# A change to a kernel

A Trainium2 kernel in raw Bass. Each change is traced through the code before it is run; then its result is given, and at the end why.

## The inputs

From the reference program:

~~~python
D_MODEL = 1024
BATCH = 1
SEQ = 512
DEPTH = 2
CHUNK = 64
Q_BLOCK = 128
D_MIX = D_MODEL
SSD_WIDTH = D_MIX // 2
SSD_HEAD_DIM = 64
SSD_HEADS = SSD_WIDTH // SSD_HEAD_DIM
SSD_GROUPS = 2
SSD_HPG = SSD_HEADS // SSD_GROUPS
SSD_STATE = 128
SSD_CONV = 4
SSD_CONV_DIM = SSD_WIDTH + 2 * SSD_GROUPS * SSD_STATE
SSD_IN = SSD_WIDTH + SSD_CONV_DIM + SSD_HEADS
FOX_WIDTH = D_MIX // 4
FOX_HEAD_DIM = 64
FOX_HEADS = FOX_WIDTH // FOX_HEAD_DIM
FOX_IN = 3 * FOX_WIDTH + FOX_HEADS
SCONV_WIDTH = D_MIX - SSD_WIDTH - FOX_WIDTH
SCONV_K = 3
SCONV_IN = 3 * SCONV_WIDTH
D_IN_PROJ = SSD_IN + FOX_IN + SCONV_IN
D_FF = 2816
ALPHA = (2 * DEPTH) ** 0.25
BETA = (8 * DEPTH) ** -0.25
LN_EPS = 1e-5
RMS_EPS = 1e-5
N_SUB = 3
_first_inputs = first_inputs
_narrow_inputs = first_inputs
GRID_W = 64
CTX_LEN = 256
N_MIXERS = 2
GQA_HEADS = 16
GQA_KV_HEADS = 4
GQA_GROUP = GQA_HEADS // GQA_KV_HEADS
GQA_HEAD_DIM = D_MODEL // GQA_HEADS
MLA_HEADS = 16
MLA_Q_RANK = (3 * D_MODEL) // 8
def setup_inputs(seed=0):
    out = dict(first_inputs(seed))
    for name, value in second_inputs(seed + 1).items():
        if name != "x":
            out[name + "_2"] = value
    return out
def setup_inputs(seed=0):
    import zlib
    import numpy as np
    out = dict(_drawn_inputs(seed))
    spreads = {}
    factors = {'fox_f_bias': 4.432,
     'ctx_2': 4.912,
     'gqa_q_norm_2': 8.0,
     'gqa_k_norm_2': 8.0,
     'mla_q_norm_2': 8.0,
     'mla_kv_norm_2': 8.0}
    for name, (base, spread) in spreads.items():
        noise = np.random.default_rng([zlib.crc32(name.encode()), seed]).standard_normal(out[name].shape)
        drawn = base * np.exp(spread * noise) if base else spread * noise
        out[name] = __import__('jax').numpy.asarray(drawn.astype(out[name].dtype))
    for name, factor in factors.items():
        out[name] = (out[name] * factor).astype(out[name].dtype)
    return out
~~~

## The kernel

This version passes the check below. Parts that the changes do not touch are left out, as marked.

~~~python
from contextlib import ExitStack
import concourse.bass as bass
from concourse import mybir
F32 = mybir.dt.float32
F32R = mybir.dt.float32r
ALU = mybir.AluOpType
ACT = mybir.ActivationFunctionType
AX_X = mybir.AxisListType.X
P = 128
D = 1024
DC = D // P
SEQ = 512
CTX = 256
KEYS = SEQ + CTX
# ... lines 15 to 21 left out
UNROLL = 4
# ... lines 23 to 25 left out
FOX_H, HD = 4, 64
XBC, Z, FQ, FK, CG, XIN, BG = 0, 8, 12, 14, 16, 18, 20
# ... lines 28 to 32 left out
QC, KVC = 3, 2
MOD = 24
# ... lines 35 to 39 left out
        self.ada, self.streams, self.src, self.row, self.dst = ada, streams, src, row, dst
        self.width = tpu * kc * out
        self.spu = 2 if ada else 1
        self.tiles = row if row else tpu
        self.events = 1 if evac == "gateup" else self.tiles
        self.nbuf = 4 if row or (self.tiles >= 2 and len(streams) == 1) else 2
def schedule(stop):
    both = ("lat", "ctx")
    s = [("ln", "in", "lat", LN_EPS), ("ada0",), ("mod", 0, "lat")]
    def lin(*a, **k):
# ... lines 50 to 79 left out
    for st in both:
# ... lines 81 to 86 left out
    for st in both:
# ... lines 88 to 112 left out
def number(sched):
# ... lines 114 to 118 left out
    events = 4
# ... lines 120 to 125 left out
    for item in sched:
# ... lines 127 to 144 left out
def steps(eng, lo, hi):
    full = (hi - lo) // UNROLL
    first = 0
    if full >= 2:
# ... lines 149 to 151 left out
        first = full * UNROLL
    for i in range(first, hi - lo):
        yield i // UNROLL, i % UNROLL, lo + i
def at(i, n=1):
    return bass.ds(i, n)
def param_table():
    cols, n = {}, 0
    def add(name, width):
# ... lines 160 to 183 left out
def build(nc, t_in, out, stop):
    sched = schedule(stop)
    unit_tiles, occupant, ada_done = number(sched)
    cols, n_params = param_table()
    with ExitStack() as ctx:
# ... lines 189 to 191 left out
        used = {}
        def place(name, shape, dt, offset):
            size = 4
            for d in shape[1:]:
                size *= d
            used[name] = (offset, offset + size)
            assert offset + size <= arena_bytes, (name, offset + size)
            return nc.alloc_sbuf_tensor_at(name, shape, dt, offset=base + offset)
        def after(*names):
            return (max(used[n][1] for n in names) + 31) // 32 * 32
        def sem(name):
            return ctx.enter_context(nc.semaphore(name))
# ... lines 204 to 210 left out
        ident = place("ident", [P, P], F32, after("par"))
        ones = place("ones", [P, P], F32, after("ident"))
        tri = place("tri", [P, P], F32, after("ones"))
        past = place("past", [P, 4, P], F32, after("tri"))
# ... lines 215 to 227 stand in the diff
        x_ctx = place("x_ctx", [P, DC, CTX], F32, ctx0)
        hc_hi = place("hc_hi", [P, DC, CTX], F32R, after("x_ctx"))
        hc_lo = place("hc_lo", [P, DC, CTX], F32R, after("hc_hi"))
        ones_r = place("ones_r", [P, P], F32R, arena_bytes - 4 * P)
        kept = place("kept", [P, 2 * MOD], F32, arena_bytes - 4 * P - 8 * MOD)
# ... lines 233 to 237 left out
        hidc_hi = place("hidc_hi", [P, G2, CTX], F32R, after("hid2_lo"))
        hidc_lo = place("hidc_lo", [P, G2, CTX], F32R, after("hidc_hi"))
        gate_t = place("gate_t", [P, 2, SEQ], F32, after("hid_lo"))
        val_t = place("val_t", [P, 2, SEQ], F32, after("gate_t"))
        relu_t = place("relu_t", [P, 2, KEYS], F32, after("hidc_lo"))
# ... lines 243 to 249 stand in the diff
        brow = place("brow", [P, 4, 2 * P], F32, after("xrow"))
        dtrow = place("dtrow", [P, 4, 12], F32, after("brow"))
        sp = {n: place(f"sp_{n}", [P, 4, 12], F32, after("dtrow") + 192 * i)
              for i, n in enumerate(["v", "n", "e", "d", "z", "z2", "p", "dt"])}
# ... lines 254 to 256 left out
        cacc = place("cacc", [P, 4, SEQ], F32, used["h_hi"][0])
        fcum = place("fcum", [P, 4, SEQ], F32, used["h_lo"][0])
# ... lines 259 to 314 left out
        mk_lo = place("mk_lo", [P, DC, KEYS], F32R, used["mk"][0])
        mv_lo = place("mv_lo", [P, 6, D], F32R, used["mv"][0])
        kpe_lo = place("kpe_lo", [P, KEYS], F32R, used["kpe"][0])
        mq_lo = place("mq_lo", [P, DC, SEQ], F32R, used["mq"][0])
        qpe_lo = place("qpe_lo", [P, 4, SEQ], F32R, used["qpe"][0])
        cqn_hi = place("cqn_hi", [P, QC, SEQ], F32R, ctx0)
        cqn_lo = place("cqn_lo", [P, QC, SEQ], F32R, after("cqn_hi"))
        ckvn_hi = place("ckvn_hi", [P, KVC, KEYS], F32R, after("cqn_lo"))
        ckvn_lo = place("ckvn_lo", [P, KVC, KEYS], F32R, after("ckvn_hi"))
        assert after("ckvn_lo") <= A
# ... lines 325 to 331 stand in the diff
        MODT = {"lat": mod_lat, "ctx": mod_ctx}
        NT = {"lat": SEQ, "ctx": CTX}
        COL0 = {"lat": 0, "ctx": SEQ}
        def pc(name, i=0, n=1):
            return par[:, cols[name][0] + i:cols[name][0] + i + n]
        def operand(ln, st):
            if ln.src == "hid":
                return HID[st] if ln.name.startswith("mlp") else (hid_hi, hid_lo)
            if ln.src == "ckvn":
                return ckvn_hi[:, :, COL0[st]:COL0[st] + NT[st]], ckvn_lo[:, :, COL0[st]:COL0[st] + NT[st]]
# ... lines 342 to 353 left out
            return tile % ln.nbuf + (2 if st == "ctx" else 0)
        s_par = sem("params_loaded")
        s_x = sem("x_loaded")
# ... lines 357 to 359 left out
        s_const = sem("constants_ready")
# ... lines 361 to 367 left out
        s_keep = sem("ada_sums_kept")
        s_evac = sem("tile_evacuated")
        s_gate = sem("gate_activated")
# ... lines 371 to 378 stand in the diff
        s_rstd = sem("ln_rstd")
        s_scal = sem("ln_scaled")
        s_aff = sem("ln_affine")
# ... lines 382 to 385 left out
        s_xa = sem("x_times_alpha")
# ... lines 387 to 474 left out
        for j, item in enumerate(sched):
            if (item[0] == "ln" and sched[j - 1][0] == "lin") or (item[0] == "mod" and sched[j - 1][0] == "ada0"):
                nxt = next((i for i in range(j, len(sched)) if sched[i][0] not in ("ln", "mod")), None)
                if nxt is not None and sched[nxt][0] == "lin":
                    early[j] = nxt
        class Walk:
            def __init__(self):
                self.ln = self.mod = self.mixer = 0
                self.hid = 0
                self.h_chunks = 0
                self.splits = 0
# ... lines 486 to 491 stand in the diff
        @block.sync
        def _(eng):
            eng.dma_start(par[:, :], t_in["params"]).then_inc(s_par, 16)
            eng.dma_start(swaps[:, :, :], t_in["swaps"]).then_inc(s_par, 16)
            eng.dma_start(x_lat[:, :, :], t_in["xT"].rearrange("(c p) t -> p c t", p=P)).then_inc(s_x, 16)
# ... lines 497 to 504 left out
            for item in sched:
# ... lines 506 to 534 left out
                if item[0] == "lin" and item[1].name == "mix_out_1":
                    ln = item[1]
                    eng.wait_ge(s_tile, ln.t0 + 1)
                    eng.dma_start(x_ctx[:, :, :], t_in["ctxT"].rearrange("(c p) t -> p c t", p=P)).then_inc(s_x, 16)
# ... lines 539 to 548 left out
            if stop:
                eng.wait_ge(s_xa, sum(DC for i in sched if i[0] == "mod"))
# ... lines 551 to 553 left out
        def _(eng):
            n = [0]
            def const(ins):
                ins.then_inc(s_const, 1)
                n[0] += 1
            const(eng.memset(ones[:, :], 1.0))
            const(eng.memset(ident[:, :], 0.0))
# ... lines 561 to 567 stand in the diff
            const(eng.affine_select(out=ident[:, :], in_=ident[:, :], compare_op=ALU.not_equal, fill=1.0, base=0,
                                    pattern=[[-1, P]], channel_multiplier=1))
            const(eng.affine_select(out=tri[:, :], in_=ones[:, :], compare_op=ALU.is_ge, fill=0.0, base=0,
                                    pattern=[[1, P]], channel_multiplier=-1))
            const(eng.affine_select(out=past[:, 3, :], in_=past[:, 3, :], compare_op=ALU.is_gt, fill=0.0, base=0,
                                    pattern=[[-1, P]], channel_multiplier=1))
            const(eng.affine_select(out=negmask[:, :], in_=negmask[:, :], compare_op=ALU.is_ge, fill=NEG, base=0,
                                    pattern=[[-1, P]], channel_multiplier=1))
            for b in range(2):
# ... lines 577 to 584 stand in the diff
                        eng.tensor_scalar(x[:, k, :], x[:, k, :], ALPHA, None, ALU.mult).then_inc(s_xa, 1)
                    w.mod += 1
                elif item[0] == "mixer":
                    b = 8 * w.mixer
                    eng.wait_ge(m_sp, NSP * (w.mixer + 1))
                    for it in range(8):
                        c, g = divmod(it, 2)
                        if it or w.mixer:
                            eng.wait_ge(m_pre, b + it)
# ... lines 594 to 600 stand in the diff
            eng.wait_ge(s_par, 32)
            eng.wait_ge(s_const, N_CONST)
            eng.activation(c_act[:, 0:DC], pc("c1", 0, DC), ACT.Silu).then_inc(s_cact, 1)
            eng.activation(c_act[:, DC:3 * DC], pc("c2", 0, 2 * DC), ACT.Silu).then_inc(s_cact, 1)
            eng.activation(ones_r[:, :], ones[:, :], ACT.Copy).then_inc(s_cact, 1)
# ... lines 606 to 615 left out
            def evacuate(ln, i, it, pos):
                if ln.evac == "gateup":
                    t = w.hid + i
                    eng.wait_ge(s_tile, i * 2 + (ln.t0 + 2))
                    eng.activation(gate_t[:, pos % 2, 0:SEQ], ps[:, tile_bank(ln, 2 * pos, "lat"), :], ACT.Silu)\
                       .then_inc(s_gate, 1)
                    eng.wait_ge(s_evac, i + (ln.e0 + 1))
                    eng.activation(hid_hi[:, at(i), :], val_t[:, pos % 2, 0:SEQ].unsqueeze(1), ACT.Copy)\
                       .then_inc(s_hidhi, 1)
                elif ln.evac == "relu2":
                    for q in range(2):
                        eng.wait_ge(s_tile, i * 2 + (ln.t0 + q + 1))
                        eng.wait_ge(s_hid, i * 2 + (w.hid + q - 1))
                        for st in ln.streams:
# ... lines 630 to 635 stand in the diff
                                               relu_t[:, q, COL0[st]:COL0[st] + NT[st]].unsqueeze(1), ACT.Copy)
                        a.then_inc(s_hidhi, 1)
            def linear(ln, following):
                lag = min(2, ln.n)
                for it, u, i in steps(eng, lag, ln.n):
                    eng.wait_ge(s_tile, (i - 2) * ln.tiles + (ln.t0 + ln.tiles))
                    round_weights(ln, i, it, lag + u)
                    evacuate(ln, i - 2, it, u)
                finish(ln, lag, following)
                if ln.evac in ("gateup", "relu2"):
# ... lines 646 to 656 stand in the diff
            def layer_norm(name, st, eps):
                x, n, nt = X[st], w.ln, NT[st] // P
                for k in range(DC):
                    eng.wait_ge(s_cent, DC * n + k + 1)
# ... lines 661 to 667 stand in the diff
                    eng.activation(x[:, k, :], x[:, k, :], ACT.Identity, bias=pc("ln_b_" + name, k),
                                   scale=pc("ln_g_" + name, k)).then_inc(s_aff, 1)
                w.ln += 1
            def modulate(m, st):
                hi = H[st][0]
                for k in range(DC):
                    eng.wait_ge(s_h32, DC * w.mod + k + 1)
                    eng.activation(hi[:, k, :], h32[:, k % 4, 0:NT[st]], ACT.Copy).then_inc(s_hhi, 1)
                w.mod += 1
                w.h_chunks += DC
            def mixer(l):
# ... lines 679 to 682 left out
                for p, pair in enumerate(PAIRS):
                    eng.wait_ge(m_conv, 32 * M + 8 * (p + 1))
                    for q, t in enumerate(pair):
                        eng.activation(proj[:, XBC + t, :], cacc[:, 2 * (p % 2) + q, :], ACT.Silu,
                                       bias=pc(f"conv_b_{l}", t)).then_inc(m_silu, 1)
# ... lines 688 to 726 left out
                for g in range(2):
                    eng.wait_ge(m_ms, 2 * M + g + 1)
                    eng.activation(ss[("am", "ab")[g]][:, :, :].rearrange("p a t -> p (a t)"), ps[:, g, :], ACT.Sqrt,
                                   scale=1.0 / 256, bias=eps_t[:, 1:2]).then_inc(m_sd, 1)
# ... lines 731 to 741 left out
            def norm_gqa():
                eng.wait_ge(s_evac, w.events)
# ... lines 744 to 753 left out
            def norm_mla():
                eng.wait_ge(s_evac, w.events)
                eng.wait_ge(s_xa, DC * w.mod)
# ... lines 757 to 776 left out
            def attention(kind):
                a = ATT[kind]
                eng.wait_ge(s_evac, w.events)
# ... lines 780 to 782 left out
                for run in map(lambda r: Run(*r), a["runs"]):
# ... lines 784 to 788 left out
                    for b in range(w.blocks, last + 1):
                        if b < last:
# ... lines 791 to 793 left out
                            eng.activation(a["prob"][:, b % RING, 0:run.nq], ps[:, B_PT + b % 2, 0:run.nq], ACT.Exp,
                                           scale=a["scale"]).then_inc(t_p, 1)
# ... lines 796 to 828 left out
        def _(eng):
            w = Walk()
            eng.wait_ge(s_const, N_CONST)
            eng.wait_ge(s_par, 32)
            def ada_sums(m, i, a, b):
                eng.wait_ge(s_ada, a + 1)
                nv = vectors(m)
                for q in range(2):
                    for v in range(nv):
                        mm = eng.matmul(ps[:, B_ADA, at(48 * m + v + (i * 2 + q) * nv)], ada_acc[:, b, v, q * P:(q + 1) * P],
                                        ones[:, 0:1], start=True, stop=True, skip_group_check=True)
                mm.then_inc(s_asum, 1)
# ... lines 841 to 844 left out
            def linear(ln):
                if ln.src in ("cqn", "ckvn"):
                    eng.wait_ge(s_hlo, w.h_chunks)
                def chunk_ready(n_st, k):
                    if ln.src == "hid":
                        eng.wait_ge(s_hid, w.hid - ln.kc + k + 1)
                    elif ln.src not in ("cqn", "ckvn"):
                        eng.wait_ge(s_hlo, w.h_chunks - DC * (len(ln.streams) - n_st) + k + 1)
                def main(u, i, first=False):
                    eng.wait_ge(s_wlo, i + (ln.g0 + 1))
                    slot = (ln.g0 + u) % 2
                    if first:
                        eng.wait_ge(s_evac, ln.e_first)
                    elif ln.evac == "gateup":
                        eng.wait_ge(s_evac, i + (ln.e0 - 1))
                    if ln.row:
                        toks = [(st, t) for st in ln.streams for t in range(NT[st] // P)]
                        for t, (st, tt) in enumerate(toks):
                            hi, lo = operand(ln, st)
                            if first and t:
                                eng.wait_ge(s_evac, ln.e0)
                            if t >= 4:
                                eng.wait_ge(s_evac, i * ln.row + (ln.e0 + t - 3))
                            elif ln.n > 1:
                                eng.wait_ge(s_evac, i * ln.row + (ln.e0 + 1 - ln.row + max(range(t, ln.row, 4))))
                            for k in range(ln.kc):
# ... lines 871 to 874 left out
                                mm = passes(ps[:, t % 4, 0:ln.out], hi[:, k, xs], lo[:, k, xs], w_hi[:, slot, ws],
                                            w_lo[:, slot, ws], k == 0, k == ln.kc - 1)
                            mm.then_inc(s_tile, 1)
                    else:
                        for q in range(ln.tpu):
                            tile = u * ln.tpu + q
                            if first and q:
                                eng.wait_ge(s_evac, ln.e0)
                            if ln.evac != "gateup" and not (first and q < ln.nbuf):
                                eng.wait_ge(s_evac, i * ln.tpu + (ln.e0 + q - ln.nbuf + 1))
                            for st in ln.streams:
                                hi, lo = operand(ln, st)
                                for k in range(ln.kc):
# ... lines 888 to 890 left out
                                    mm = passes(ps[:, tile_bank(ln, tile, st), 0:NT[st]], w_hi[:, slot, ws],
                                                w_lo[:, slot, ws], hi[:, k, 0:NT[st]], lo[:, k, 0:NT[st]], k == 0,
                                                k == ln.kc - 1)
                            mm.then_inc(s_tile, 1)
# ... lines 895 to 897 left out
                main(0, 0, first=True)
                for it, u, i in steps(eng, 1, ln.n):
                    main(u + 1, i)
                    ada(u, i - 1)
                ada(ln.n - 1, ln.n - 1)
# ... lines 903 to 930 stand in the diff
                eng.wait_ge(s_evac, w.events)
                for c in range(4):
                    if c == 0:
# ... lines 934 to 937 left out
                    for t in range(4):
                        eng.transpose(ps[:, 4, t * P:(t + 1) * P], proj[:, XBC + t, cs], ident[:, :])
# ... lines 940 to 942 left out
                def ssd_pre(it):
# ... lines 944 to 957 left out
                    eng.matmul(ps[:, 2, 260:264], ones[:, :], ah, start=True, stop=True).then_inc(m_pre, 1)
                def ssd_y(it):
# ... lines 960 to 962 left out
                    for q in range(2):
                        for hh in range(2):
                            h = 2 * q + hh
                            o = ps[hh * HD:(hh + 1) * HD, 3, q * P:(q + 1) * P]
                            mm = eng.matmul(o, xdt[:, h, :], ss["mmat"][:, h, :], start=True, stop=(c == 0),
                                            skip_group_check=True)
                            if c:
                                mm = eng.matmul(o, state[:, g, h * HD:(h + 1) * HD], ss["cdec"][:, h, :], start=False,
                                                stop=True, skip_group_check=True)
                    if c < 3:
                        mm = eng.matmul(ps[:, 3, 2 * P:4 * P], brow[:, c, g * P:(g + 1) * P],
                                        xdec[:, :, :].rearrange("p a t -> p (a t)"), start=True, stop=True,
                                        skip_group_check=True)
                    mm.then_inc(m_y, 1)
                def fox_scores(f):
# ... lines 978 to 990 left out
                    eng.matmul(ps[:, 4, i * P:n], ident[:, :], negmask[:, :], start=False, stop=True,
                               skip_group_check=True).then_inc(m_fs, 1)
                def fox_out(f):
# ... lines 994 to 1003 left out
                    for j in range(i + 1):
                        mm = eng.matmul(ps[(h % 2) * HD:(h % 2 + 1) * HD, 6, 0:P], vrow[:, j, h * HD:(h + 1) * HD],
                                        fprobT[:, j, :], start=(j == 0), stop=(j == i), skip_group_check=True)
                    mm.then_inc(m_fo, 1)
# ... lines 1008 to 1014 left out
                for g in range(2):
                    eng.wait_ge(m_ysq, 4 * M + 2 * g + 2)
                    for q in range(2):
                        mm = eng.matmul(ps[:, g, :], ones[:, :], proj[:, Z + 2 * g + q, :], start=(q == 0), stop=(q == 1))
                    mm.then_inc(m_ms, 1)
                w.mixer += 1
                w.h_chunks += DC
            def swap(x, b, which):
                eng.matmul(ps[:, 4 + b, :], swaps[:, which, :], x, start=True, stop=True).then_inc(r_sw, 1)
            def norm_gqa():
# ... lines 1025 to 1033 left out
                eng.wait_ge(s_evac, w.events)
# ... lines 1035 to 1041 left out
            def norm_mla():
                eng.wait_ge(s_evac, w.events)
                eng.wait_ge(n_sq, w.nsq + KVC)
                for c0, n, bank in ((0, SEQ, 0), (SEQ, CTX, 1)):
                    for t in range(KVC):
                        mm = eng.matmul(ps[:, bank, 0:n], ones[:, :], msq[:, t, c0:c0 + n], start=(t == 0),
                                        stop=(t == KVC - 1))
                mm.then_inc(n_ms, 1)
                eng.wait_ge(n_sq, w.nsq + KVC + QC)
                for t in range(QC):
                    mm = eng.matmul(ps[:, 2, :], ones[:, :], msq[:, KVC + t, 0:SEQ], start=(t == 0), stop=(t == QC - 1))
                mm.then_inc(n_ms, 1)
# ... lines 1054 to 1058 left out
            def rope_mla():
                eng.wait_ge(s_evac, w.events)
# ... lines 1061 to 1065 left out
            def attention(kind):
# ... lines 1067 to 1072 left out
                for run in map(lambda r: Run(*r), a["runs"]):
                    U = len(run.units)
                    U0, S0, B0 = w.units, w.heads, w.blocks
                    def for_max(s, u):
# ... lines 1077 to 1084 left out
                        mm = passes(o, qh[hp, tile, qs], ql[hp, tile, qs], kh[hp, kt, ks], kl[hp, kt, ks], True,
                                    kind == "gqa")
                        if kind == "mla":
                            mm = passes(o, qpe_hi[rp, rt, qs], qpe_lo[rp, rt, qs], kpe_hi[rp, ks], kpe_lo[rp, ks], False,
                                        True)
                        mm.then_inc(t_s, 1)
                    def scores(s, j):
# ... lines 1092 to 1102 left out
                        eng.matmul(o, ones_r[:, :], a["diag"][:, (S0 + s) % 2, 0:run.nq], start=False, stop=True,
                                   skip_group_check=True).then_inc(t_st, 1)
                    def outputs(s, j):
# ... lines 1106 to 1112 left out
                        first, last = j == 0, j == run.kb - 1
# ... lines 1114 to 1128 left out
                                for u in run.share[j]:
                                    for_max(s + 1, u)
                        if i >= 2:
                            outputs(*steps_all[i - 2])
# ... lines 1133 to 1139 stand in the diff
                        ada_sums(0, i, i, i % 2)
                elif item[0] == "lin":
# ... lines 1142 to 1147 stand in the diff
                    w.mod += 1
                    w.h_chunks += DC
                elif item[0] == "mixer":
                    mixer(item[1])
                elif item[0] == "gqa":
                    norm_gqa()
                    attention("gqa")
                elif item[0] == "mla_norm":
# ... lines 1156 to 1161 left out
        def _(eng):
            w = Walk()
            eng.wait_ge(s_par, 32)
            eng.wait_ge(s_const, N_CONST)
            eng.wait_ge(s_cact, 3)
            eng.sem_inc(s_evac, 4)
            def split_weights(ln, i, it, pos):
                G, slot = ln.G0 + pos * ln.spu, (ln.g0 + pos) % 2
                eng.wait_ge(s_whi, i + (ln.g0 + 1))
                eng.tensor_tensor(w_lo[:, slot, 0:ln.width], raw[:, G % RAW, 0:ln.width],
                                  w_hi[:, slot, 0:ln.width].bitcast(F32), ALU.subtract).then_inc(s_wlo, 1)
            def ada_unit(m, G, it, spu, i, a, b, parts):
# ... lines 1174 to 1178 left out
                for k in range(DC):
                    for v in range(nv):
# ... lines 1181 to 1184 left out
                        else:
                            eng.wait_ge(s_part, parts + ((k - 1) * nv + v + 1))
                            ins = eng.scalar_tensor_tensor(acc, weights[:, :, k, :], c_act[:, c:c + 1], acc, ALU.mult,
# ... lines 1188 to 1197 left out
            def evacuate(ln, i, it, pos):
                if ln.evac == "gateup":
# ... lines 1200 to 1203 left out
                    eng.tensor_tensor(val_t[:, pos % 2, 0:SEQ], ps[:, tile_bank(ln, 2 * pos + 1, "lat"), :],
                                      gate_t[:, pos % 2, 0:SEQ], ALU.mult).then_inc(s_evac, 1)
                    eng.wait_ge(s_hidhi, i + (h + 1))
                    eng.tensor_tensor(hid_lo[:, at(i), :], val_t[:, pos % 2, 0:SEQ].unsqueeze(1),
                                      hid_hi[:, at(i), :].bitcast(F32), ALU.subtract).then_inc(s_hid, 1)
                elif ln.evac == "relu2":
                    h = w.hid
                    for q in range(2):
                        eng.wait_ge(s_gate, i * 2 + (h + q + 1))
                        for st in ln.streams:
# ... lines 1214 to 1219 stand in the diff
                            a = eng.tensor_tensor(HID[st][1][:, at(i * 2 + q), :], relu_t[:, q, c].unsqueeze(1),
                                                  HID[st][0][:, at(i * 2 + q), :].bitcast(F32), ALU.subtract)
                        a.then_inc(s_hid, 1)
                elif ln.row:
                    for t in range(ln.row):
                        eng.wait_ge(s_tile, i * ln.row + (ln.t0 + t + 1))
                        eng.tensor_copy(row_dest(ln, i, t), ps[:, t % 4, 0:ln.out]).then_inc(s_evac, 1)
                else:
                    for q in range(ln.tpu):
                        m = i * ln.tpu + q
                        eng.wait_ge(s_tile, m + (ln.t0 + 1))
                        for st in ln.streams:
                            tile = ps[:, tile_bank(ln, pos * ln.tpu + q, st), 0:NT[st]].unsqueeze(1)
                            if ln.evac == "copy":
                                a = eng.tensor_copy(dest(ln, st, m), tile)
                            else:
                                xm = X[st][:, at(m), :]
                                a = eng.scalar_tensor_tensor(xm, tile, MODT[st][:, at(m + 2 * DC)], xm, ALU.mult,
                                                             ALU.add)
# ... lines 1239 to 1249 stand in the diff
            def linear(ln, following):
                lag = min(2, ln.n)
                eng.wait_ge(s_evac, ln.e0)
                if ln.evac == "resid":
                    eng.wait_ge(s_xa, DC * w.mod)
# ... lines 1255 to 1259 left out
                    evacuate(ln, i - 2, it, u)
                ada(ln, ln.n - 1, 0, ln.n - 1)
                finish(ln, lag, following)
                w.events = ln.e0 + ln.n * ln.events
# ... lines 1264 to 1289 stand in the diff
                x, mod, lo = X[st], MODT[st], H[st][1]
                eng.wait_ge(s_asum, ada_done[m])
                if m in KEPT.values():
                    eng.wait_ge(s_keep, sorted(KEPT.values()).index(m) + 1)
                sums = kept[:, :] if m in KEPT.values() else ps[:, B_ADA, 48 * m:48 * m + MOD * nv]
                cols_m = sums.rearrange("p (a v) -> p a v", v=nv)[:, :, v:v + 1]
                eng.tensor_tensor(mod[:, :].unsqueeze(2), cols_m, pc(f"ada_b_{m}", 0, MOD).unsqueeze(2), ALU.add)\
                   .then_inc(s_mod, 1)
                eng.wait_ge(s_mod, 3 * w.mod + 1)
                eng.tensor_scalar(mod[:, DC:2 * DC], mod[:, DC:2 * DC], 1.0, None, ALU.add).then_inc(s_mod, 1)
                half = 0.5 if m in (0, 2, 3, 5) else 1.0
                eng.tensor_scalar(mod[:, 2 * DC:], mod[:, 2 * DC:], half, None, ALU.mult).then_inc(s_mod, 1)
                eng.wait_ge(s_mod, 3 * w.mod + 3)
                c0 = DC * w.mod
                for k in range(DC + 1):
                    if k < DC:
                        if st == "ctx" and m == 6:
                            eng.wait_ge(s_x, 32)
# ... lines 1308 to 1313 left out
                        eng.tensor_scalar(h32[:, k % 4, 0:NT[st]], x[:, k, :], mod[:, DC + k:DC + k + 1],
                                          mod[:, k:k + 1], ALU.mult, ALU.add).then_inc(s_h32, 1)
                    if k:
                        eng.wait_ge(s_hhi, w.h_chunks + k)
                        eng.tensor_tensor(lo[:, k - 1, :], h32[:, (k - 1) % 4, 0:NT[st]],
                                          H[st][0][:, k - 1, :].bitcast(F32), ALU.subtract).then_inc(s_hlo, 1)
                w.mod += 1
                w.h_chunks += DC
            def mixer(l):
# ... lines 1323 to 1329 left out
                eng.wait_ge(s_evac, w.events)
# ... lines 1331 to 1393 left out
                def ssd_operands(it):
# ... lines 1395 to 1409 left out
                    eng.tensor_tensor(ss["mmat"][:, :, :], ss["lmat"][:, :, :],
                                      cbm[:, :].unsqueeze(1).broadcast_to([P, 4, P]), ALU.mult).then_inc(m_mul, 1)
# ... lines 1412 to 1416 left out
                def ssd_evac(it):
                    i, (c, g) = 8 * M + it, divmod(it, 2)
                    eng.wait_ge(m_y, i + 1)
                    for q in range(2):
                        y = proj[:, XBC + 2 * g + q, c * P:(c + 1) * P]
                        eng.scalar_tensor_tensor(y, y, pc(f"ssd_d_{l}", 2 * g + q), ps[:, 3, q * P:(q + 1) * P],
                                                 ALU.mult, ALU.add).then_inc(m_sev, 1)
# ... lines 1424 to 1427 left out
                    elif c < 3:
# ... lines 1429 to 1432 left out
                        eng.tensor_tensor(state[:, g, :], state[:, g, :], new, ALU.add).then_inc(m_sev, 1)
# ... lines 1434 to 1447 left out
                def fox_norm(f):
                    F, n, r = 16 * M + f, (f % 4 + 1) * P, psumr[:, f % 4:f % 4 + 1]
                    eng.wait_ge(m_fp, F + 1)
                    eng.reciprocal(r, r).then_inc(m_fn, 1)
# ... lines 1452 to 1478 left out
                for g in range(2):
                    eng.wait_ge(m_sd, 2 * M + g + 1)
                    r = ss[("am", "ab")[g]][:, :, :].rearrange("p a t -> p (a t)")
                    eng.reciprocal(r, r).then_inc(m_rn, 1)
# ... lines 1483 to 1489 left out
                for t in range(DC):
                    src = proj[:, (XBC + t if t < 4 else FQ + t - 4 if t < 6 else BG + t - 6), :]
                    eng.wait_ge(s_hhi, w.h_chunks + t + 1)
                    eng.tensor_tensor(h_lo[:, t, :], src, h_hi[:, t, :].bitcast(F32), ALU.subtract).then_inc(s_hlo, 1)
                w.mixer += 1
                w.h_chunks += DC
            def rotate(x, tab, tmp, b, r):
# ... lines 1497 to 1500 left out
                eng.tensor_tensor(x, x, tmp, ALU.add).then_inc(r_out, 1)
            def norm_gqa():
                eng.wait_ge(s_rope, 16)
                eng.wait_ge(s_evac, w.events)
                for j, (x, t, gain) in enumerate(GQA_JOBS):
                    b, o = j % 2, w.nout + 2 * j
                    eng.wait_ge(n_sd, w.nms + j + 1)
                    eng.reciprocal(gpt[:, b, :], gpt[:, b, :]).then_inc(n_out, 1)
# ... lines 1509 to 1515 left out
            def norm_mla():
                eng.wait_ge(s_rope, 32)
                eng.wait_ge(s_evac, w.events)
                o = w.nout
                for p, (x, n, width, gain) in enumerate(((ckv, KVC, KEYS, "mkv_norm"), (cq, QC, SEQ, "mq_norm"))):
                    r = msd[:, p, 0:width]
                    eng.wait_ge(n_sd, w.nms + p + 1)
                    eng.reciprocal(r, r).then_inc(n_out, 1)
# ... lines 1524 to 1530 left out
                for t in range(QC + KVC):
# ... lines 1532 to 1534 left out
                    eng.tensor_tensor(lo[:, c, :], x[:, c, :], hi[:, c, :].bitcast(F32), ALU.subtract).then_inc(s_hlo, 1)
                rotate(kpe[:, 0:SEQ], mcos, msd[:, 0, 0:SEQ], 0, w.rope)
                w.nms, w.nout, w.rope, w.h_chunks = w.nms + 2, o, w.rope + 1, w.h_chunks + QC + KVC
            def rope_mla():
                eng.wait_ge(s_evac, w.events)
# ... lines 1540 to 1544 left out
            def attention(kind):
                a = ATT[kind]
                eng.wait_ge(s_asum, ada_done[KEPT[kind]])
                eng.tensor_copy(kept[:, :], ps[:, B_ADA, 48 * KEPT[kind]:48 * KEPT[kind] + 2 * MOD]).then_inc(s_keep, 1)
                eng.wait_ge(r_out, 3 * w.rope)
                for i, (x, hi, lo) in enumerate(a["split"]):
                    eng.wait_ge(t_sh, w.splits + i + 1)
                    eng.tensor_tensor(lo, x, hi.bitcast(F32), ALU.subtract).then_inc(t_sl, 1)
# ... lines 1553 to 1573 left out
                        eng.scalar_tensor_tensor(a["diag"][:, (S0 + s) % 2, 0:run.nq].rearrange("p (t q) -> p t q", q=P),
                                                 ident[:, :].unsqueeze(1).broadcast_to([P, run.qt, P]), -1.0,
                                                 m[:, 0, 0:run.qt].unsqueeze(2).broadcast_to([P, run.qt, P]), ALU.mult,
                                                 ALU.mult).then_inc(t_dg, 1)
# ... lines 1578 to 1641 left out
STOP = 0
def kernel(**inputs):
# ... lines 1644 to 1648 left out
    def tiles(w, kc, per):
# ... lines 1650 to 1746 left out
    used = {"params", "swaps", "xT"} | {i[1].name for i in schedule(STOP) if i[0] == "lin"}
# ... lines 1748 to 1754 left out
~~~

## The check

Each version is built for the chip and then run in the instruction-level simulator with its race detector on. The run must end, and the outputs must be finite and agree with the reference within bounds. A version can fail by a data race, a semaphore race, a deadlock, NaN or inf, wrong values, a read of memory that it has not written, or a refusal by the build. The simulator fills memory that was never written with NaN and refuses most reads of bytes that still belong to an earlier tile.

## Change 1, to the kernel above

~~~diff
--- before.py
+++ after.py
@@ -215,13 +215,10 @@
         negmask = place("negmask", [P, P], F32, after("past"))
         blocks = place("blocks", [P, P], F32, after("negmask"))
         swaps = place("swaps", [P, 2, P], F32, after("blocks"))
-        mean_w = place("mean_w", [P, 1], F32, after("swaps"))
-        c_act = place("c_act", [P, 3 * DC], F32, after("mean_w"))
+        c_act = place("c_act", [P, 3 * DC], F32, after("swaps"))
         mod_lat = place("mod_lat", [P, MOD], F32, after("c_act"))
         mod_ctx = place("mod_ctx", [P, MOD], F32, after("mod_lat"))
-        dev = place("dev", [P, 4], F32, after("mod_ctx"))
-        rstd = place("rstd", [P, 4], F32, after("dev"))
-        eps_t = place("eps_t", [P, 3], F32, after("rstd"))
+        eps_t = place("eps_t", [P, 3], F32, after("mod_ctx"))
         nmax = place("nmax", [P, HEADS], F32, after("eps_t"))
         psumr = place("psumr", [P, HEADS], F32, after("nmax"))
         ctx0 = (after("psumr") + 63) // 64 * 64
@@ -243,7 +240,10 @@
         sq = place("sq", [P, DC, SEQ], F32, A)
         h32 = place("h32", [P, 4, SEQ], F32, after("sq"))
         ada_acc = place("ada_acc", [P, 2, 2, 2 * P], F32, after("val_t"))
-        diag = place("diag", [P, 2, 4, P], F32, after("h32"))
+        rstd = place("rstd", [P, SEQ], F32, after("h32"))
+        x_sum = {"lat": place("x_sum_lat", [P, SEQ], F32, after("ada_acc")),
+                 "ctx": place("x_sum_ctx", [P, CTX], F32, after("relu_t"))}
+        assert after("x_sum_lat") <= used["kept"][0] and after("x_sum_ctx") <= after("val_t")
         proj = place("proj", [P, NPROJ, SEQ], F32, A)
         vrow = place("vrow", [P, 4, FOX_H * HD], F32, after("proj"))
         xrow = place("xrow", [P, 4, SSD_H * SSD_P], F32, after("vrow"))
@@ -325,7 +325,7 @@
         y2_hi = place("y2_hi", [P, DC, SEQ], F32R, A)
         y2_lo = place("y2_lo", [P, DC, SEQ], F32R, after("y2_hi"))
         ps = ctx.enter_context(nc.psum_tensor("ps", [P, 8, SEQ], F32))
-        B_MEAN, B_RSTD, B_STAT, B_ADA = 4, 5, 6, 7
+        B_MEAN, B_VAR, B_ADA = 4, 5, 7
         X = {"lat": x_lat, "ctx": x_ctx}
         H = {"lat": (h_hi, h_lo), "ctx": (hc_hi, hc_lo)}
         HID = {"lat": (hid2_hi, hid2_lo), "ctx": (hidc_hi, hidc_lo)}
@@ -371,8 +371,8 @@
         s_hidhi = sem("hidden_rounded")
         s_hid = sem("hidden_split")
         s_sum = sem("ln_sums")
-        s_diag = sem("ln_diagonals")
-        s_bc = sem("ln_broadcasts")
+        s_xsum = sem("ln_partial_sums")
+        s_pair = sem("ln_squares_paired")
         s_cent = sem("ln_centred")
         s_sq = sem("ln_squared")
         s_dev = sem("ln_deviation")
@@ -486,6 +486,7 @@
                 self.units = self.heads = self.blocks = 0
                 self.nsq = self.nms = self.nout = self.rope = 0
                 self.events = 4
+                self.xsum = 0
         def raw_ready(eng, g, it, spu):
             eng.wait_ge(s_raw[g % RAW], 16 * (g // RAW + 1) + it * (16 * spu))
         block = ctx.enter_context(nc.Block())
@@ -561,7 +562,6 @@
             const(eng.memset(negmask[:, :], 0.0))
             const(eng.memset(blocks[:, :], 0.0))
             const(eng.memset(past[:, :, :], 1.0))
-            const(eng.memset(mean_w[:, :], 1.0 / D))
             for i, e in enumerate((LN_EPS, RMS_EPS, NORM_EPS)):
                 const(eng.memset(eps_t[:, i:i + 1], e))
             eng.wait_ge(s_const, n[0])
@@ -577,8 +577,23 @@
                 eng.wait_ge(s_const, n[0])
                 const(eng.memset(blocks[b * HD:(b + 1) * HD, b * HD:(b + 1) * HD], 1.0))
             w = Walk()
-            for item in sched:
-                if item[0] == "mod":
+            def partial_sums(streams, e0):
+                for k in range(1, DC - 1):
+                    if e0:
+                        eng.wait_ge(s_evac, e0 + k + 1)
+                    for st in streams:
+                        if k > 1:
+                            eng.wait_ge(s_xsum, w.xsum + (k - 2) * len(streams) + streams.index(st) + 1)
+                        eng.tensor_tensor(x_sum[st][:, :], X[st][:, 0, :] if k == 1 else x_sum[st][:, :], X[st][:, k, :],
+                                          ALU.add).then_inc(s_xsum, 1)
+                w.xsum += (DC - 2) * len(streams)
+            eng.wait_ge(s_const, n[0])
+            eng.wait_ge(s_x, 16)
+            partial_sums(("lat",), 0)
+            for j, item in enumerate(sched):
+                if item[0] == "lin" and sched[j + 1][0] == "ln":
+                    partial_sums(item[1].streams, item[1].e0)
+                elif item[0] == "mod":
                     x, h0 = X[item[2]], DC * w.mod
                     for k in range(DC):
                         eng.wait_ge(s_h32, h0 + k + 1)
@@ -594,7 +609,7 @@
                         eng.tensor_copy(ss["ab"][:, :, :], a_row[:, c, 4 * g:4 * g + 4].unsqueeze(2)
                                         .broadcast_to([P, 4, P])).then_inc(m_ab, 1)
                     w.mixer += 1
-        N_CONST = 6 + 3 + 4 + 2
+        N_CONST = 5 + 3 + 4 + 2
         @block.scalar
         def _(eng):
             w = Walk()
@@ -630,6 +645,7 @@
                             a = eng.activation(relu_t[:, q, COL0[st]:COL0[st] + NT[st]],
                                                ps[:, tile_bank(ln, 2 * pos + q, st), 0:NT[st]], ACT.Relu)
                         a.then_inc(s_gate, 1)
+                    for q in range(2):
                         eng.wait_ge(s_evac, i * 2 + (ln.e0 + q + 1))
                         for st in ln.streams:
                             a = eng.activation(HID[st][0][:, at(i * 2 + q), :],
@@ -646,11 +662,12 @@
                     w.hid += ln.n * ln.events
             def finish(ln, lag, following):
                 for j, i in enumerate(range(ln.n - lag, ln.n)):
-                    if ln.tiles > ln.nbuf:
+                    first = ln.events > ln.nbuf or (ln.events > 1 and i == ln.n - 1)
+                    if first:
                         evacuate(ln, i, 0, i)
                     if following:
                         ahead(following, j, j + 1)
-                    if ln.tiles <= ln.nbuf:
+                    if not first:
                         evacuate(ln, i, 0, i)
                 if following:
                     ahead(following, lag, 2)
@@ -661,7 +678,7 @@
                     eng.activation(sq[:, k, 0:NT[st]], x[:, k, :], ACT.Square).then_inc(s_sq, 1)
                 eng.wait_ge(s_sum, 2 * n + 2)
                 e = 0 if eps == LN_EPS else 2
-                eng.activation(dev[:, 0:nt], ps[:, B_STAT, 8:8 + nt], ACT.Sqrt, bias=eps_t[:, e:e + 1])\
+                eng.activation(rstd[:, 0:NT[st]], ps[:, B_VAR, 0:NT[st]], ACT.Sqrt, scale=1.0 / D, bias=eps_t[:, e:e + 1])\
                    .then_inc(s_dev, 1)
                 for k in range(DC):
                     eng.wait_ge(s_scal, DC * n + k + 1)
@@ -903,28 +920,18 @@
                 if ln.evac in ("gateup", "relu2"):
                     w.hid += ln.n * ln.events
             def layer_norm(name, st, eps):
-                x, n, nt = X[st], w.ln, NT[st] // P
+                x, n, nt = X[st], w.ln, NT[st]
+                eng.wait_ge(s_xsum, w.xsum)
+                eng.matmul(ps[:, B_MEAN, 0:nt], ones[:, :], x_sum[st][:, :], start=True, stop=False,
+                           skip_group_check=True)
                 eng.wait_ge(s_evac, w.events)
-                if n == 0:
-                    eng.wait_ge(s_x, 16)
-                eng.wait_ge(s_xa, DC * w.mod)
-                for t in range(nt):
-                    for k in range(DC):
-                        mm = eng.matmul(ps[:, B_STAT, t:t + 1], x[:, k, t * P:(t + 1) * P], mean_w[:, 0:1],
-                                        start=(k == 0), stop=(k == DC - 1), skip_group_check=True)
+                eng.matmul(ps[:, B_MEAN, 0:nt], ones[:, :], x[:, DC - 1, :], start=False, stop=True,
+                           skip_group_check=True).then_inc(s_sum, 1)
+                for p in range(DC // 2):
+                    eng.wait_ge(s_pair, DC // 2 * n + p + 1)
+                    mm = eng.matmul(ps[:, B_VAR, 0:nt], ones[:, :], sq[:, 2 * p, 0:nt], start=(p == 0),
+                                    stop=(p == DC // 2 - 1), skip_group_check=True)
                 mm.then_inc(s_sum, 1)
-                eng.wait_ge(s_diag, 2 * n + 1)
-                eng.matmul(ps[:, B_MEAN, 0:nt * P], ones[:, :], diag[:, 0, 0:nt, :].rearrange("p a t -> p (a t)"),
-                           start=True, stop=True).then_inc(s_bc, 1)
-                for k in range(DC):
-                    eng.wait_ge(s_sq, DC * n + k + 1)
-                    for t in range(nt):
-                        mm = eng.matmul(ps[:, B_STAT, 8 + t:9 + t], sq[:, k, t * P:(t + 1) * P], mean_w[:, 0:1],
-                                        start=(k == 0 and t == 0), stop=(k == DC - 1), skip_group_check=True)
-                mm.then_inc(s_sum, 1)
-                eng.wait_ge(s_diag, 2 * n + 2)
-                eng.matmul(ps[:, B_RSTD, 0:nt * P], ones[:, :], diag[:, 1, 0:nt, :].rearrange("p a t -> p (a t)"),
-                           start=True, stop=True).then_inc(s_bc, 1)
                 w.ln += 1
             def mixer(l):
                 M = w.mixer
@@ -1133,7 +1140,8 @@
                     w.units, w.heads, w.blocks = U0 + HEADS * U, S0 + HEADS, B0 + len(steps_all)
                 w.splits += len(a["split"])
                 w.h_chunks += DC * (2 if kind == "gqa" else 1)
-            for item in sched:
+            w.xsum = DC - 2
+            for j, item in enumerate(sched):
                 print("MARK", nc.get_next_instruction_name(), item[0], item[1].name if item[0]=="lin" else item[1:])
                 if item[0] == "ada0":
                     for i in range(ADA_UNITS):
@@ -1142,6 +1150,8 @@
                     ln = item[1]
                     linear(ln)
                     w.events = ln.e0 + ln.n * ln.events
+                    if sched[j + 1][0] == "ln":
+                        w.xsum += (DC - 2) * len(ln.streams)
                 elif item[0] == "ln":
                     layer_norm(*item[1:])
                 elif item[0] == "mod":
@@ -1214,6 +1224,7 @@
                             c = slice(COL0[st], COL0[st] + NT[st])
                             a = eng.tensor_tensor(relu_t[:, q, c], relu_t[:, q, c], relu_t[:, q, c], ALU.mult)
                         a.then_inc(s_evac, 1)
+                    for q in range(2):
                         eng.wait_ge(s_hidhi, i * 2 + (h + q + 1))
                         for st in ln.streams:
                             c = slice(COL0[st], COL0[st] + NT[st])
@@ -1239,11 +1250,12 @@
                         a.then_inc(s_evac, 1)
             def finish(ln, lag, following):
                 for j, i in enumerate(range(ln.n - lag, ln.n)):
-                    if ln.tiles > ln.nbuf:
+                    first = ln.events > ln.nbuf or (ln.events > 1 and i == ln.n - 1)
+                    if first:
                         evacuate(ln, i, 0, i)
                     if following:
                         ahead(following, j, j + 1)
-                    if ln.tiles <= ln.nbuf:
+                    if not first:
                         evacuate(ln, i, 0, i)
                 if following:
                     ahead(following, lag, 2)
@@ -1264,26 +1276,25 @@
                 if ln.evac in ("gateup", "relu2"):
                     w.hid += ln.n * ln.events
             def layer_norm(name, st, eps):
-                x, n, nt = X[st], w.ln, NT[st] // P
-                idb = ident[:, :].unsqueeze(1).broadcast_to([P, nt, P])
+                x, n, nt = X[st], w.ln, NT[st]
+                def pair(p):
+                    eng.wait_ge(s_sq, DC * n + 2 * p + 2)
+                    eng.tensor_tensor(sq[:, 2 * p, 0:nt], sq[:, 2 * p, 0:nt], sq[:, 2 * p + 1, 0:nt], ALU.add)\
+                       .then_inc(s_pair, 1)
                 eng.wait_ge(s_sum, 2 * n + 1)
-                if n:
-                    eng.wait_ge(s_diag, 2 * n)
-                eng.tensor_tensor(diag[:, 0, 0:nt, :], idb, ps[:, B_STAT, 0:nt].unsqueeze(2).broadcast_to([P, nt, P]),
-                                  ALU.mult).then_inc(s_diag, 1)
-                eng.wait_ge(s_bc, 2 * n + 1)
                 eng.wait_ge(s_evac, w.events)
                 for k in range(DC):
-                    eng.tensor_tensor(x[:, k, :], x[:, k, :], ps[:, B_MEAN, 0:NT[st]], ALU.subtract).then_inc(s_cent, 1)
+                    eng.scalar_tensor_tensor(x[:, k, :], ps[:, B_MEAN, 0:nt], -1.0 / D, x[:, k, :], ALU.mult, ALU.add)\
+                       .then_inc(s_cent, 1)
+                    if k >= 3 and k % 2:
+                        pair(k // 2 - 1)
+                pair(DC // 2 - 1)
                 eng.wait_ge(s_dev, n + 1)
-                eng.reciprocal(rstd[:, 0:nt], dev[:, 0:nt]).then_inc(s_rstd, 1)
+                eng.reciprocal(rstd[:, 0:nt], rstd[:, 0:nt]).then_inc(s_rstd, 1)
                 eng.wait_ge(s_rstd, n + 1)
-                eng.tensor_tensor(diag[:, 1, 0:nt, :], idb, rstd[:, 0:nt].unsqueeze(2).broadcast_to([P, nt, P]),
-                                  ALU.mult).then_inc(s_diag, 1)
-                eng.wait_ge(s_bc, 2 * n + 2)
                 eng.wait_ge(s_cent, DC * n + DC)
                 for k in range(DC):
-                    eng.tensor_tensor(x[:, k, :], x[:, k, :], ps[:, B_RSTD, 0:NT[st]], ALU.mult).then_inc(s_scal, 1)
+                    eng.tensor_tensor(x[:, k, :], x[:, k, :], rstd[:, 0:nt], ALU.mult).then_inc(s_scal, 1)
                 w.ln += 1
             def modulate(m, st):
                 nv, v = (1, 0) if m < 6 else (2, int(st == "ctx"))
~~~

### Trace

1. The diff, in order.
- `mean_w`, `dev` and the [P, 4] `rstd` go; `c_act` and `eps_t` close the gaps.
- `rstd` becomes [P, SEQ] after `h32`, where `diag` was. `x_sum_lat` follows `ada_acc`; `x_sum_ctx` follows `relu_t`; one assert is added.
- PSUM: `B_MEAN, B_VAR, B_ADA = 4, 5, 7`.
- Semaphores: `s_diag` and `s_bc` become `s_xsum` and `s_pair`. `Walk` gains `xsum`.
- GpSimd: one memset goes, `partial_sums` is added, and `N_CONST` starts with 5.
- Scalar and Vector: `relu2` is split into two q loops, `finish` gets a new rule for `first`, and the layer norm is rewritten. Tensor: a layer norm of 2 + 4 matmuls and `xsum` counting.

2. Constants. The memsets left are ones, ident, negmask, blocks and past, which is 5. Then come 3 for eps, 4 affine_selects and 2 block memsets. The sum 5 + 3 + 4 + 2 = 14 matches `N_CONST`.

3. Placement. `diag` took 2·4·128·4 = 4096 bytes after `h32`, and `rstd` takes 2048 there, so `rstd` ends below where `diag` ended. `x_sum_lat` adds 2048 bytes and is bounded by the assert against `kept`. `x_sum_ctx` is 1024 bytes and ends at or below `after("val_t")`, so it may share bytes with gate_t or val_t but not with ada_acc. The left-out base offsets prevent a total.

4. First norm. GpSimd waits `s_x` 16, then k = 1..6 gives six increments. k = 1 writes `x_sum` from chunks 0 and 1. k = 2 waits for 0 + 0 + 0 + 1 = 1, and k = 6 waits for 5. Tensor starts with `w.xsum = DC - 2` = 6 and waits for 6. Is x[:, 7] ordered after the DMA on Tensor, whose own `s_x` wait is gone? The increment that it waits for follows GpSimd's `s_x` wait, so the order carries through. The second `s_x` DMA is issued after a tile of mix_out_1, far later, so 16 cannot be met by it.

5. Later norms. A residual linear writes chunk m with event e0 + m + 1. GpSimd at k = 1 waits e0 + 2, which covers chunks 0 and 1; k = 6 waits e0 + 7. With two streams, the k = 2 ctx wait is xsum + 0 + 1 + 1 = xsum + 2, exactly the ctx increment of k = 1. Both engines advance by 6 per stream. Chunk 7 is read by Tensor after `s_evac` reaches `w.events` = e0 + 8. The sum is chunks 0 to 6 plus chunk 7, so all eight are counted once. If a linear on its own stream preceded another linear before the norm, its sums would be missed; the schedule lines are left out, so this is not claimed.

6. Removed `s_xa` wait on Tensor. Is x read while GpSimd still multiplies by ALPHA? The Vector `resid` linear has `eng.wait_ge(s_xa, DC * w.mod)` before its evacuations, and Tensor waits for those. Closed.

7. PSUM bank 4 before the `s_evac` wait. The first matmul has `start=True` into bank 4 while Vector may still evacuate the last tiles. Linears use `ps[:, t % 4]` or `tile % ln.nbuf`, plus 2 for ctx only, with nbuf 2 there when there are two streams, so banks 0 to 3. The Trainium skill's PSUM page makes collisions a matter of the same bank and quadrant, so bank 4 is clear.
For lat followed directly by ctx, is bank 4 overwritten while Vector centres lat? Tensor has finished waiting for `s_pair` 4n + 4. pair(3) waits `s_sq` 8n + 8, and Square number 8 waits `s_cent` 8n + 8. All eight reads of bank 4 are over by then.

8. Bank 5. Tensor's first ctx write waits for `s_pair` 4(n+1) + 1. Vector increments it only after its lat `s_dev` wait, thus after Scalar's Sqrt has read bank 5. Closed.

9. Squares. Vector centres k = 0..3, then pair(0) waits `s_sq` 2. At k = 5 pair(1) waits 4, at k = 7 pair(2) waits 6, and at the end pair(3) waits 8. Scalar needs only `s_cent` for these, and each awaited centre has been issued earlier, so there is no cycle. Tensor reads sq[2p] after the matching `s_pair`. The next norm's Squares overwrite sq after Scalar waited `s_sum` 2n + 2, which follows all Tensor reads and, through `s_pair`, all Vector reads.

10. `rstd`. Scalar writes Sqrt(sum/1024 + eps); Vector waits `s_dev`, takes the reciprocal in place, then waits `s_rstd` before multiplying. The next Sqrt follows Scalar's waits for `s_scal` up to 8n + 8. The Vector page warns that a same-engine read after write needs a semaphore, and `s_rstd` is that wait. Are Squares still reading x when it is scaled? `s_dev` follows all Squares.

11. Values and operands. Ones times x_sum plus ones times chunk 7 gives the full column sum on 128 rows. The centring computes sum·(-1/1024) + x, with one PSUM input and one SBUF input. Output width 512 fp32 is one bank. GpSimd touches SBUF only. start and stop flags open and close each group once, the two groups in different banks.

12. Lifetime of x_sum. Tensor reads it before `s_sum`, Vector centres only after that, and GpSimd rewrites it only after evacuations of a later linear. Vector cannot centre x before GpSimd's reads finish, since `s_sum` follows the `s_xsum` wait. Could another tenant take these bytes while they live? The down projection reads hid, which lies below gate_t. gate_t and val_t are written by a gateup, and none stands between the partial sums and their norm. Tables loaded by the sync queue and attention buffers are in left-out lines, so nothing is claimed there.

13. `relu2`. Unit i, q = 1: Scalar waits `s_hid` i·2 + w.hid, the previous unit's second split, done by Vector in the earlier unit. Scalar does Relu 0 and Relu 1; Vector squares 0 and 1 on `s_gate`; Scalar rounds on `s_evac`; Vector subtracts on `s_hidhi`. The order is the same on both sides, and no wait points forward. The increments per unit stay 2 on each semaphore.

14. `finish`. For gateup events = 1, so `first` is false as before (tiles 2, nbuf 4). For 6 rows, events 6 > 4, as before. For two-tile linears only i = n - 1 now evacuates before `ahead`. Does Tensor need the following weights to finish unit n - 1? Its `s_wlo` wait is for its own unit, already split. Its bank waits refer to evacuations of unit n - 2 or earlier, issued at j = 0. Scalar and Vector use the same test, so relu2's handshake stays aligned. No cycle.

15. GpSimd queue. `partial_sums` blocks until event e0 + 7, and the next GpSimd work is a modulation or mixer that follows the norm. The linear itself needs only earlier `s_xa` increments, which precede it in GpSimd's list. Closed.

16. Weighing. No printed line gives a fault. The riskiest new access is the matmul into bank 4 ahead of the `s_evac` wait, closed for lat then ctx by `eng.wait_ge(s_pair, DC // 2 * n + p + 1)` and the `s_sq` wait behind it. What remains is aliasing of `x_sum_lat` in left-out placements. The forecast is that the version passes.

Verdict before the run: it passes the check (chance of passing: 82 in 100).

### Result

The version passed the check.

## Why change 1 passed

A near version failed with a data race:

~~~text
RaceCondition: Serialization hazard (Pool instruction with Q7 core 0 writing SBUF partitions 64-79 then Pool instruction with Q7 core 4 writing SBUF partitions 64-79): the earlier instruction is Pool instruction #19 and engine Pool is only synchronized with Pool instructions through #18 when the current instruction issues; two Q7 cores both reading, or both writing, the same 16 SBUF partitions at the same time can corrupt data and hang the Pool engine (seen on trn2 hardware). Make the Pool engine wait for the earlier instruction's completion before it issues the current one.
Earlier instruction:
[cut]
~~~

From that version to this one:

~~~diff
--- before.py
+++ after.py
@@ -588,4 +588,5 @@
                                           ALU.add).then_inc(s_xsum, 1)
                 w.xsum += (DC - 2) * len(streams)
+            eng.wait_ge(s_const, n[0])
             eng.wait_ge(s_x, 16)
             partial_sums(("lat",), 0)
~~~

The easiest place to break is GpSimd's move from setup to its new early work. The last setup write is `const(eng.memset(blocks[b * HD:(b + 1) * HD, b * HD:(b + 1) * HD], 1.0))` with b = 1, on partitions 64 to 127. Cores are counted from the operand's start, so core 0 writes 64-79. The next Pool compute instruction is the first add of `partial_sums(("lat",), 0)`, on all 128 partitions, where core 4 writes 64-79 of `x_sum`.

The added `eng.wait_ge(s_const, n[0])` stands between them, with n[0] = 5 + 3 + 4 + 2 = 14, so every constant write is complete first. `eng.wait_ge(s_x, 16)` waits only for a DMA.

The near version lacks just that wait. Its message names core 0 then core 4 writing 64-79, with Pool synchronized only through #18. #19 is likely the b = 1 memset, because the loop's own wait covers everything before it. The different tensors do not matter. The rule comes from the message: two Q7 cores must not both write the same 16 partitions at once. The GPSIMD page supports the premise that consecutive Pool instructions are no barrier between cores.

The later adds start at partition 0, and each chained read of `x_sum` has its `s_xsum` wait. Behaviour on a chip: not run.

The trace in hindsight. The forecast was right. The pass rested on steps 4 to 10, whose counts hold on recounting: six `s_xsum` increments per stream, `s_evac` at e0 + 8 before chunk 7, and `s_sq` 2, 4, 6, 8 for the pairs. The trace missed the deciding hazard: step 4 begins at "GpSimd waits `s_x` 16" and leaves out the `s_const` wait before it, step 2 counts the block memsets without their start partitions, and step 15 looks only for blocking. Step 16 therefore names bank 4 as the riskiest access. Steps 3, 5 and 12 left placements or schedule order open on left-out lines; the result settles them for the check only.

To carry over. When new GpSimd compute work is put right after setup writes that start at a nonzero partition, map the Q7 cores from each operand's start partition. Check that the queue waits for the last such write before another core writes the same 16 partitions, even in a different tensor.
